# A change to a kernel

A Trainium2 kernel in raw Bass. Each change is traced through the code before it is run; then its result is given, and at the end why.

## The inputs

From the reference program:

~~~python
D_MODEL = 1024
BATCH = 1
SEQ = 512
DEPTH = 2
DEC_BATCH = 8
DEC_SEQ = 8
PAST_LEN = 4096
PAGE_SIZE = 128
N_MIXERS = 2
N_LAYERS_A = (DEPTH + 1) // 2
N_LAYERS_B = DEPTH // 2
PLE_DIM = 256
CONV_W = 4
D_RNN = 1536
N_BLOCKS_A = 6
BLOCK_A = D_RNN // N_BLOCKS_A
LRU_C = 8.0
INNER_M = 2 * D_MODEL
N_HEADS_M = 4
HEAD_DIM_M = INNER_M // N_HEADS_M
QKV_BLOCK = 4
N_QKV_BLOCKS = INNER_M // QKV_BLOCK
CHUNK_M = 64
D_FF = ((8 * D_MODEL + 3 * 256 - 1) // (3 * 256)) * 256
EPS = 1e-6
kernel_name = "hybrid_rglru_mlstm_decoder_step"
~~~

The reference program's inputs, by name, type and shape:

~~~text
x_prompt: float32 [1, 512, 1024]
x_sample: float32 [8, 8, 1024]
state_rglru_conv: float32 [1, 8, 3, 1536]
state_rglru_h: float32 [1, 8, 1536]
state_mlstm_conv: float32 [1, 8, 3, 2048]
state_mlstm_C: float32 [1, 8, 4, 512, 512]
state_mlstm_n: float32 [1, 8, 4, 512]
state_mlstm_m: float32 [1, 8, 4]
p_prompt: float32 [2, 1, 512, 256]
p_sample: float32 [2, 8, 8, 256]
norm_mix: float32 [2, 1024]
norm_ffn: float32 [2, 1024]
norm_final: float32 [1024]
rg_w_in: float32 [1, 1024, 3072]
rg_conv_w: float32 [1, 4, 1536]
rg_conv_b: float32 [1, 1536]
rg_w_r: float32 [1, 6, 256, 256]
rg_b_r: float32 [1, 1536]
rg_w_i: float32 [1, 6, 256, 256]
rg_b_i: float32 [1, 1536]
rg_lambda: float32 [1, 1536]
rg_w_out: float32 [1, 1536, 1024]
ml_w_in: float32 [1, 1024, 4096]
ml_conv_w: float32 [1, 4, 2048]
ml_conv_b: float32 [1, 2048]
ml_w_q: float32 [1, 512, 4, 4]
ml_w_k: float32 [1, 512, 4, 4]
ml_w_v: float32 [1, 512, 4, 4]
ml_w_gates: float32 [1, 6144, 8]
ml_b_gates: float32 [1, 8]
ml_norm: float32 [1, 2048]
ml_w_out: float32 [1, 2048, 1024]
ffn_w_up: float32 [2, 1024, 5632]
ffn_w_down: float32 [2, 2816, 1024]
ple_w_proj: float32 [2, 256, 1024]
ple_w_gate: float32 [2, 1024, 1024]
ple_b_gate: float32 [2, 1024]
~~~

## The kernel

This version passes the check below. Parts that the changes do not touch are left out, as marked.

~~~python
import itertools
from contextlib import ExitStack, contextmanager
import concourse.bass as bass
from concourse import mybir
F32 = mybir.dt.float32
F32R = mybir.dt.float32r
ALU = mybir.AluOpType
ACT = mybir.ActivationFunctionType
ds = bass.ds
P = 128
D_MODEL, SEQ, DEC_B, DEC_S = 1024, 512, 8, 8
N_STOK = DEC_B * DEC_S
GROUP_T = N_STOK // 2
T = SEQ + N_STOK
HALF_T = T // 2
HALF_TP = SEQ - HALF_T
D_RNN, INNER, D_FF, PLE = 1536, 2048, 2816, 256
CONV_W, TAIL = 4, 3
HEADS, HD = 4, 512
CX, CR, CI, CF = D_MODEL // P, D_RNN // P, INNER // P, D_FF // P
# ... lines 21 to 95 left out
PIECES = [(h + {"hn": -1, "next qs": 1, "next ks": 1}.get(name, 0), name.split()[-1], banks)
          for h in range(HEADS) for name, banks in head_order(h)] + [(HEADS - 1, "hn", (4,))]
BANKS = {(h, name): banks for h, name, banks in PIECES}
DONE = {(h, name): i + 1 for i, (h, name, _) in enumerate(PIECES)}
DIAG_USED = [max(DONE[h, name] for name in ("v4", "qt", "qs", "kt", "ks", "vs")) for h in range(HEADS)]
def at(h, name):
    return BANKS[h, name][0]
FREED = {(h, name, b): sum(b in banks for _, _, banks in PIECES[:i + 1])
         for i, (h, name, own) in enumerate(PIECES) for b in own}
PROBS_AT = [0, 512, 896, 1152, 1280]
TOKEN_TILES = [(i * P, min(P, T - i * P)) for i in range(-(-T // P))]
# ... lines 107 to 109 left out
        self.step, self.at, self.k, self.j, self.per = step, 0, 0, None, 0
# ... lines 111 to 134 left out
def hybrid_trunk(nc, I, O):
    ctx = ExitStack()
    with ctx:
        def sb_in(stack, name, shape, dt=F32):
            return stack.enter_context(nc.sbuf_tensor(name, shape, dt))
# ... lines 140 to 142 left out
        def sem(name, credit=0):
            s = ctx.enter_context(nc.semaphore(name))
            credits[id(s)] = credit
            return s
# ... lines 147 to 202 left out
        with ExitStack() as p1:
            above(p1, "weights1", 24)
            A_HI, A_LO = sb_in(p1, "A_HI", kb36, F32R), sb_in(p1, "A_LO", kb36, F32R)
# ... lines 206 to 222 left out
        with ExitStack() as pt:
# ... lines 224 to 227 left out
        with ExitStack() as p0:
# ... lines 229 to 243 left out
        with ExitStack() as pl:
            above(pl, "weightsl", 24 + 36)
            X_ROWS = sb_in(pl, "X_ROWS", [P, len(TOKEN_TILES), D_MODEL])
# ... lines 247 to 250 left out
        with ExitStack() as pj:
            above(pj, "weightsj", 24 + 36)
            P_PROJ = sb_in(pj, "P_PROJ", [P, CX, T])
        P_HI, P_LO = G_HI[:, CX - 2:CX, :], G_LO[:, CX - 2:CX, :]
        with ExitStack() as pf:
            above(pf, "weightsf", 24 + 70)
# ... lines 257 to 262 stand in the diff
            with ExitStack() as p2a:
                above(p2a, "inputs2", 36)
                XM_PAD = sb_in(p2a, "XM_PAD", [P, 2, WPAD + 1])
                CONV_OUT = sb_in(p2a, "CONV_OUT", [P, 2, WPAD + 1])
                GATE_W = sb_in(p2a, "GATE_W", [P, 3 * CI, 4, 8])
# ... lines 268 to 290 stand in the diff
        spare = RG_STATE_IN[:, :, :].rearrange("p c r -> p (c r)")
        rows_of = [SAMPLE_ROWS[:, :, :], spare[:, 0:3 * N_STOK].rearrange("p (k t) -> p k t", k=3)]
        KEY_SEL = spare[:, 3 * N_STOK:3 * N_STOK + 8].rearrange("p (g j) -> p g j", g=2)
# ... lines 294 to 299 stand in the diff
        psv = ps[:, :, :].rearrange("p (s m h) n -> p s m h n", s=2, m=2)
        raw_loaded = [sem(f"raw_loaded{i}") for i in range(4)]
        hi_ready = sem("hi_ready")
# ... lines 303 to 307 left out
        x_loaded = [sem(f"x_loaded{i}") for i in range(len(TOKEN_TILES))]
# ... lines 309 to 331 left out
        stored, y_stored, y_tile = sem("stored"), sem("y_stored"), [sem(f"y_tile{i}") for i in range(len(TOKEN_TILES))]
# ... lines 333 to 340 left out
        piece_done = sem("piece_done")
        bank_freed = [sem(f"bank{i}_freed") for i in range(8)]
# ... lines 343 to 345 left out
        v_stack_hi, kw_hi, k_sums = sem("v_stack_hi"), sem("kw_hi"), sem("k_sums")
        den_squared = sem("den_squared")
# ... lines 348 to 353 stand in the diff
        states_out, xf_ready = sem("states_out"), sem("xf_ready")
        G_MIX, G_FFN, C_RCW, C_RCB, C_BR, C_BI, C_LAM = 0, 16, 32, 80, 92, 104, 116
# ... lines 356 to 382 left out
        def _(sp):
# ... lines 384 to 490 left out
            with nc.allow_non_contiguous_dma(reason="small weights and gate vectors, once"):
                for i, name in enumerate(("ml_w_q", "ml_w_k", "ml_w_v")):
                    sp.dma_start(QKV_BLOCKS[:, i, 0:CI], I[name][0].rearrange("(c b) i o -> (b i) c o", c=CI)).then_inc(wqkv_loaded, 16)
                for i in range(4):
                    for m in range(3):
                        sp.dma_start(GATE_W[i:P:4, m * CI:m * CI + CI],
                                     I["ml_w_gates"][0, m * INNER:m * INNER + INNER].rearrange("(c b o) g -> b c (o g)", c=CI, o=4)
# ... lines 498 to 504 left out
            def o_job(m):
                for k in range(4):
                    slab(w_slab(ml_in, k, slice(INNER + m * 256, INNER + m * 256 + 256)))
            def load_c(n):
                slot, (u, half) = n % CSLOTS, divmod(n % (2 * UNITS), 2)
                g, kc = divmod(u, 4)
                b = 4 * g + 2 * half
                sp.wait_ge(c_stored[slot], 16 * (n // CSLOTS) + 16 * FIRST)
                sp.dma_start(C_HALVES[:, slot], I["state_mlstm_C"][0, b:b + 2, n // (2 * UNITS), kc * P:kc * P + P, :]
                             .rearrange("b p v -> p b v")).then_inc(c_loaded[slot], 16)
            def store_c(n):
                h, slot, (u, half) = n // (2 * UNITS), n % CSLOTS, divmod(n % (2 * UNITS), 2)
                g, kc = divmod(u, 4)
                b = 4 * g + 2 * half
                for bank in (4 + 2 * half, 5 + 2 * half):
# ... lines 520 to 531 stand in the diff
                    sp.wait_ge(bank_freed[bank], FREED[h - 1, name, bank])
                sp.wait_ge(piece_done, DONE[h - 1, "ds"])
                sp.dma_start(PROBS[:, 0:SEQ], ROWS_KEPT[h:h + 1, 0:SEQ].broadcast_to([P, SEQ])).then_inc(rows_spread, 16)
# ... lines 535 to 541 left out
            sp.dma_start(ROWS_KEPT[:, 0:T], MAX_ROW[:, :]).then_inc(rows_stored, 16)
            sp.dma_start(ROWS_KEPT[:, T:2 * T], EXP_ROW[:, :]).then_inc(rows_stored, 16)
            sp.dma_start(ROWS_KEPT[:, 2 * T:2 * T + N_STOK], OLD_W_ROW[:, :]).then_inc(rows_stored, 16)
            sp.wait_ge(rows_stored, 48)
            sp.dma_start(EXP_NEG_M[:, 0:SEQ], ROWS_KEPT[0:1, T:T + SEQ].broadcast_to([P, SEQ])).then_inc(rows_spread, 16)
            for h in range(HEADS):
                for v in range(2 * UNITS):
# ... lines 549 to 552 left out
                        o_job(0)
                    store_c(n)
                    if n and n - 1 + CSLOTS < HALVES:
# ... lines 556 to 563 stand in the diff
                if g:
                    for m in range(4, 8):
                        o_job(m)
                with loop(sp, 2, {lo_t: 8}) as j:
                    for m in range(2):
                        for k in range(4):
# ... lines 570 to 576 stand in the diff
                             (O["rg_h_s"].rearrange("l b d -> (l b) d"), RG_ROWS[24:32, :]),
                             (O["rg_conv_p"].rearrange("l b t d -> (l b t) d"), RG_ROWS[32:35, :]),
                             (O["rg_h_p"].rearrange("l b d -> (l b) d"), RG_ROWS[35:36, :]),
                             (O["ml_conv_s"].rearrange("l b t d -> (l b t) d"), ML_ROWS[0:24, :]),
                             (O["ml_conv_p"].rearrange("l b t d -> (l b t) d"), ML_ROWS[24:27, :]),
                             (O["ml_n_s"].rearrange("l b h (k p) -> (l b h k) p", p=P), N_ROWS[:, 0, :]),
                             (O["ml_n_p"].rearrange("l b h (k p) -> (l b h k) p", p=P), N_ROWS[0:16, 1, :])):
# ... lines 584 to 586 left out
            with nc.allow_non_contiguous_dma(reason="m, 36 numbers"):
                sp.dma_start(O["ml_m_p"].rearrange("l b h -> h (l b)"), M_OUT[:, 0:1]).then_inc(stored, 16)
                sp.dma_start(O["ml_m_s"].rearrange("l b h -> h (l b)"), M_OUT[:, 1:1 + DEC_B]).then_inc(stored, 16)
            for i, (t0, n) in enumerate(TOKEN_TILES):
                sp.wait_ge(y_tile[i], 2 if i in (0, 4) else 1)
                dst = O["y_prompt"][0, t0:t0 + n, :] if t0 < SEQ else O["y_sample"].rearrange("b t d -> (b t) d")
                sp.dma_start(dst, Y_ROWS[0:n, i, :]).then_inc(y_stored, 16)
            sp.wait_ge(stored, 16 * 10)
            sp.wait_ge(y_stored, 16 * len(TOKEN_TILES))
# ... lines 596 to 602 stand in the diff
            uses = [Tally(), Tally()]
            scans, ys = Tally(), Tally()
            phase = [0]
            def split_lo():
# ... lines 607 to 615 left out
                pool.tensor_tensor(W_LO[:, s], W_RAW[:, s], W_HI[:, s].bitcast(F32), ALU.subtract).then_inc(lo_ready, 1)
# ... lines 617 to 627 left out
            pool.memset(QKV_BLOCKS[:, :, CI:CI + 4, :], 0.0)
# ... lines 629 to 700 left out
            def g_lo(j, dst_h, dst_l, src):
                pool.tensor_tensor(dst_l[:, ds(j * 2, 2), :], src[:, :, :], dst_h[:, ds(j * 2, 2), :].bitcast(F32),
                                   ALU.subtract).then_inc(y_lo, 1)
# ... lines 704 to 772 left out
            pool.tensor_tensor(GATE_FOLD[:, 0:CI, 0:8], w[:, 0:CI], w[:, CI:2 * CI], ALU.add)
            pool.tensor_copy(GATE_FOLD[:, CI:2 * CI, 0:8], w[:, 2 * CI:3 * CI]).then_inc(et_ready, 1)
# ... lines 775 to 798 left out
            def key_tokens(h):
                bank = at(h, "ks")
                pool.wait_ge(bank_freed[bank], FREED[h, "ks", bank])
                pool.wait_ge(piece_done, DONE[h - 1, "nt"])
                for g in range(2):
                    t0 = SEQ + g * GROUP_T
                    for c in range(4):
                        ins = pool.tensor_copy(
# ... lines 807 to 812 stand in the diff
            v_stack(0)
            for h in range(HEADS):
                pool.wait_ge(exp_done, h + 1)
# ... lines 816 to 819 left out
                    key_tokens(h)
                if h + 1 < HEADS:
# ... lines 822 to 827 stand in the diff
                                   ALU.subtract).then_inc(y_lo, 1)
            misc.adv(STATE_JOBS)
# ... lines 830 to 848 left out
        def _(act):
# ... lines 850 to 858 left out
            def split_hi():
# ... lines 860 to 864 left out
                if isinstance(n, int) and n in SUM_SLABS:
# ... lines 866 to 869 left out
                    act.activation(SUM_HI[:, s], SUM_RAW[:, s], ACT.Copy).then_inc(hi_ready, 1)
# ... lines 871 to 875 left out
                act.activation(W_HI[:, s], W_RAW[:, s], ACT.Copy).then_inc(hi_ready, 1)
# ... lines 877 to 937 left out
            def xc_split(s):
# ... lines 939 to 943 left out
                act.activation(XC_HI[:, :, SEQ:T].rearrange("p m (b t) -> p m b t", b=DEC_B),
                               x[:, :, XB0:XB0 + DEC_B * SEG].rearrange("p m (b t) -> p m b t", b=DEC_B)[:, :, :, 0:DEC_S],
                               ACT.Copy).then_inc(xc_hi, 1)
# ... lines 947 to 980 left out
            def y_split(b):
                act.wait_ge(y_ready, b + 1)
                act.activation(Y_HI[:, 2 * b:2 * b + 2, :], Y_F32[:, :, :], ACT.Copy).then_inc(y_hi, 1)
# ... lines 984 to 1038 left out
            def sums_hi(layer, i):
                act.wait_ge(t_raw, 4 * layer + i + 1)
                act.activation(T_HI[:, 2 * i:2 * i + 2, :], TOKEN_SUMS[i % 2][:, :, :], ACT.Copy).then_inc(t_hi, 1)
            def first_product(layer, g, j):
                q = seven_number(layer, g, j)
                act.wait_ge(product_done, 4 * q + 1)
                act.activation(FIRST_PRODUCT[:, :], ps[:, seven_banks(g, j)[0][0], 0:HALF_T], ACT.Copy).then_inc(first_out, 1)
            def ffn(layer, gain, last_out, gh):
# ... lines 1047 to 1052 left out
                for g, (g0, gn) in enumerate(GROUPS):
                    for j in range(gn // 2):
# ... lines 1055 to 1082 left out
                        act.activation(gh[:, 2 * j:2 * j + 2, :], GATED[:, :, :], ACT.Copy).then_inc(y_hi, 1)
                    ks = gn // 2
                    lastg = g == len(GROUPS) - 1
                    if lastg:
                        act.wait_ge(misc_done, misc.adv() + FIRST)
                        act.activation(P_HI[:, :, 0:SEQ], ps[:, 0:4:2, 0:SEQ], ACT.Copy)
                        act.activation(P_HI[:, :, SEQ:T], ps[:, 1:4:2, 0:N_STOK], ACT.Copy).then_inc(pt_hi, 1)
# ... lines 1090 to 1097 left out
            def project(P_PROJ):
                for m in range(4):
# ... lines 1100 to 1103 left out
                    act.activation(pair4(P_PROJ[:, 2 * m:2 * m + 2, :]), psum4(s), ACT.Copy).then_inc(psum_freed[s], 1)
# ... lines 1105 to 1131 left out
            def last_ple(P_PROJ):
# ... lines 1133 to 1164 left out
                for i, c0 in ((0, 4 * P), (2, 0), (4, 4 * P)):
                    n = TOKEN_TILES[i][1]
                    act.wait_ge(gained, 9 + i)
                    act.activation(Y_ROWS[0:n, i, c0:], Y_ROWS[0:n, i, c0:], ACT.Copy, scale=RSTD_COLS[0:n, i:i + 1]).then_inc(y_tile[i], 1)
            ffn(0, G_FFN, A_HI, G_HI)
            ple(P_PROJ, G_MIX + 8, B_HI, 3)
            def ml_pads(n):
                if n:
                    act.wait_ge(conv_done, RG_N + n + FIRST)
                act.activation(XM_PAD[:, :, XB0:XB0 + DEC_B * SEG].rearrange("p m (b t) -> p m b t", b=DEC_B)[:, :, :, 0:TAIL],
                               ML_CONV_IN[:, 2 * n:2 * n + 2, :].rearrange("p m (b t) -> p m b t", b=DEC_B), ACT.Copy).then_inc(pads_ready, 1)
            def value(h, i):
                n, bank = TOKEN_TILES[i][1], at(h, f"v{i}")
                act.wait_ge(piece_done, DONE[h, f"v{i}"])
                act.activation(V_ROWS[0:n, i, :], ps[0:n, bank, :], ACT.Copy).then_inc(bank_freed[bank], 1)
            ml_pads(0)
            for n in range(8):
# ... lines 1182 to 1193 left out
                act.activation(ms, samples[:, :, :, TAIL:SEG], ACT.Copy).then_inc(xm_copied, 1)
                act.activation(ML_CONV_OUT[:, 2 * n:2 * n + 2, 0:24].rearrange("p m (b t) -> p m b t", b=DEC_B), samples[:, :, :, DEC_S:SEG], ACT.Copy)
                act.activation(ML_CONV_OUT[:, 2 * n:2 * n + 2, 24:27], XM_PAD[:, :, XB0 - TAIL:XB0], ACT.Copy).then_inc(tails_out, 1)
# ... lines 1197 to 1205 left out
                cp, cs = tight(XC[:, 2 * n:2 * n + 2, :])
                act.activation(cp, CONV_OUT[:, :, 0:SEQ], ACT.Silu)
                act.activation(cs, CONV_OUT[:, :, XB0:XB0 + DEC_B * SEG].rearrange("p m (b t) -> p m b t", b=DEC_B)[:, :, :, 0:DEC_S],
                               ACT.Silu).then_inc(xc_silu, 1)
            def query(h, c):
                bank = BANKS[h, "qt"][c]
                act.wait_ge(piece_done, DONE[h, "qt"])
                act.activation(Q_T[:, c, 0:SEQ], ps[:, bank, :], ACT.Copy).then_inc(bank_freed[bank], 1)
            def sample_columns(h, name, t):
                bank = at(h, name)
                act.wait_ge(piece_done, DONE[h, name])
                act.activation(t[:, :, SEQ:T], ps[:, bank, 0:4 * N_STOK].rearrange("p (c t) -> p c t", c=4), ACT.Copy)\
                    .then_inc(bank_freed[bank], 1)
            def value_stack(h):
                b0 = at(h, "vs")
                act.wait_ge(piece_done, DONE[h, "vs"])
                act.wait_ge(v_neg, 1)
                for g in range(2):
                    ins = act.activation(V_STACK[:, g, :], ps[:, b0 + g, :], ACT.Copy, scale=V_NEG[:, g, h:h + 1])
                ins.then_inc(v_stack_hi, 1)
            def key_stack(h):
                act.wait_ge(piece_done, DONE[h, "st"])
                act.wait_ge(lo_rows, 1)
                for g, bank in enumerate(BANKS[h, "st"]):
                    ins = act.activation(KW_STACK[:, g, :], ps[:, bank, :], ACT.Copy, scale=LO_ROWS[:, 0:1])
# ... lines 1231 to 1235 left out
            def weighted_keys(h):
                for i in range(4):
                    bank = at(h, f"r{i}")
# ... lines 1239 to 1244 stand in the diff
                act.activation(XC[:, 4 * h + v, 0:SEQ], ps[:, bank, :], ACT.Copy).then_inc(bank_freed[bank], 1)
            def sample_values(h, g):
                act.wait_ge(piece_done, DONE[h, f"n{g}"])
                act.activation(NUM_ROWS[:, g, :], ps[:, 0, :], ACT.Copy).then_inc(bank_freed[0], 1)
            def squares(h):
                act.wait_ge(bank_freed[at(h, "pv3")], FREED[h, "pv3", at(h, "pv3")])
                act.activation(Q_T[:, :, 0:SEQ], XC[:, 4 * h:4 * h + 4, 0:SEQ], ACT.Square).then_inc(squares_p, 1)
# ... lines 1252 to 1260 stand in the diff
                act.activation(SCALE_F[:, t0:t0 + n], SCALE_F[:, t0:t0 + n], ACT.Sqrt).then_inc(sd_ready, 1)
            def square_denominators(h):
                for name in ("den", "ds"):
                    bank = at(h, name)
                    act.wait_ge(bank_freed[bank], FREED[h, name, bank])
                act.activation(SCALE_F, DEN, ACT.Square, scale=EPS ** 0.5).then_inc(den_squared, 1)
            def prompt_normaliser(h):
                bank = at(h, "cn")
                act.wait_ge(piece_done, DONE[h, "cn"])
                act.activation(N_PROMPT[:, h, :], ps[:, bank, 0:4], ACT.Copy).then_inc(bank_freed[bank], 1)
            def sample_end(h):
# ... lines 1272 to 1275 left out
                act.wait_ge(piece_done, DONE[h, "nt"])
                act.activation(XC[:, 4 * h:4 * h + 4, SEQ:T], ps[:, bank, 0:4 * N_STOK].rearrange("p (v t) -> p v t", v=4), ACT.Copy)\
                    .then_inc(bank_freed[bank], 1)
                act.wait_ge(bank_freed[bank], FREED[h, "nt", bank])
                act.activation(N_Q[:, :, :], XC[:, 4 * h:4 * h + 4, SEQ:T], ACT.Square).then_inc(squares_s, 1)
            def gains(m):
                for c in range(2 * m, 2 * m + 2):
                    ins = act.activation(A_HI[:, c, :], X[:, c, :], ACT.Copy, scale=VECS1[:, G_MIX + 8 + c:G_MIX + 9 + c])
# ... lines 1284 to 1286 left out
            act.wait_ge(piece_done, DONE[0, "gates"])
            for hf in range(2):
                act.activation(SUMS[:, hf * HALF_T:hf * HALF_T + HALF_T], ps[:, 2 + hf, 0:HALF_T], ACT.Copy).then_inc(bank_freed[2 + hf], 1)
# ... lines 1290 to 1297 left out
            act.wait_ge(bank_freed[bank], FREED[0, "ks", bank])
            for g in range(2):
                t0 = SEQ + g * GROUP_T
                for c in range(4):
                    ins = act.activation(
# ... lines 1303 to 1308 stand in the diff
            link(act.activation(KEY_W_ROW[:, :], KEY_W_ROW[:, :], ACT.Exp))
            for g in range(2):
                ins = act.activation(
                    KEY_W_STACK[:, g, :].rearrange("p (j r t) -> p j r t", j=4, r=4)[:, :, 0:3, :],
                    KEY_W_ROW[:, SEQ + g * GROUP_T:SEQ + g * GROUP_T + GROUP_T].rearrange("p (j t) -> p j t", j=4)
                    .unsqueeze(2).broadcast_to([HEADS, 4, 3, DEC_S]), ACT.Copy)
            ins.then_inc(rows_ready, 1)
            key_stack(0)
            for h in range(HEADS):
                if h == 0:
                    bank = at(0, "sel2")
                    act.wait_ge(piece_done, DONE[0, "sel2"])
                    act.activation(SAMPLE_ROWS[:, :, :], ps[:, bank, 0:3 * N_STOK].rearrange("p (k t) -> p k t", k=3), ACT.Copy)\
# ... lines 1322 to 1324 left out
                else:
# ... lines 1326 to 1329 left out
                    value_stack(h)
                    value(h, 2)
# ... lines 1332 to 1337 stand in the diff
                        gains(1)
# ... lines 1339 to 1346 stand in the diff
                    gains(3)
                square_denominators(h)
# ... lines 1349 to 1363 left out
            for g in range(2):
# ... lines 1365 to 1368 left out
                with loop(act, 2, {**split_per(8), jobs: 8, uses[0]: 1, uses[1]: 1, blk: 2}) as j:
                    for m in range(2):
# ... lines 1371 to 1379 left out
                        act.activation(B_HI[:, ds(4 * j + 2 * m, 2), :], GATED[:, :, :], ACT.Copy).then_inc(y_hi, 1)
# ... lines 1381 to 1396 left out
        def _(dve):
# ... lines 1398 to 1403 left out
            def xn_lo(c0, gain, hi, lo):
                dve.wait_ge(xn_hi, hi_t.adv())
                if gain is None:
                    dve.tensor_tensor(lo[:, ds(c0, 2), :], X[:, ds(c0, 2), :], hi[:, ds(c0, 2), :].bitcast(F32),
                                      ALU.subtract).then_inc(xn_ready, 1)
                    return
                for m in range(2):
                    ins = dve.scalar_tensor_tensor(
                        lo[:, ds(c0 + m, 1), :], X[:, ds(c0 + m, 1), :], VECS1[:, ds(gain + c0 + m, 1)],
                        hi[:, ds(c0 + m, 1), :].bitcast(F32), ALU.mult, ALU.subtract)
                ins.then_inc(xn_ready, 1)
# ... lines 1415 to 1491 left out
            def rg_lo(s, k):
# ... lines 1493 to 1495 left out
                dve.tensor_tensor(W_LO[:, w], W_RAW[:, w], W_HI[:, w].bitcast(F32), ALU.subtract).then_inc(lo_dve, 1)
# ... lines 1497 to 1506 left out
            def rg_xc_lo(s):
# ... lines 1508 to 1512 left out
                dve.tensor_tensor(ls, xs, hs.bitcast(F32), ALU.subtract).then_inc(xc_ready, 1)
# ... lines 1514 to 1554 left out
            def rg_y_lo(b):
                dve.wait_ge(y_hi, b + 1)
                dve.tensor_tensor(Y_LO[:, 2 * b:2 * b + 2, :], Y_F32[:, :, :], Y_HI[:, 2 * b:2 * b + 2, :].bitcast(F32),
                                  ALU.subtract).then_inc(y_lo, 1)
# ... lines 1559 to 1626 left out
            def token_raw(layer, i):
# ... lines 1628 to 1632 left out
                dve.tensor_tensor(t[:, 3], x[:, 2], t[:, 1], ALU.subtract).then_inc(t_raw, 1)
            def token_lo(layer, i):
                raw = TOKEN_SUMS[i % 2][:, :, :]
                dve.wait_ge(t_hi, 4 * layer + i + 1)
                dve.tensor_tensor(T_LO[:, 2 * i:2 * i + 2, :], raw, T_HI[:, 2 * i:2 * i + 2, :].bitcast(F32),
                                  ALU.subtract).then_inc(t_ready, 1)
                dve.wait_ge(t_ready, 4 * layer + i + 1)
            def weight_sums(layer, g, j, s):
# ... lines 1641 to 1649 left out
                dve.tensor_tensor(s4, w12, s2, ALU.subtract).then_inc(sums_ready, 1)
            def sums_lo(layer, g, j, k):
                dve.wait_ge(hi_ready, seven_first(layer, g, j) + k + 1)
                dve.tensor_tensor(W_LO[:, k], W_RAW[:, k], W_HI[:, k].bitcast(F32), ALU.subtract)
                dve.tensor_tensor(SUM_LO[:, k], SUM_RAW[:, k], SUM_HI[:, k].bitcast(F32), ALU.subtract).then_inc(lo_dve, 1)
# ... lines 1655 to 1845 left out
            def key(h, c):
                bank = BANKS[h, "kt"][c]
                dve.wait_ge(piece_done, DONE[h, "kt"])
# ... lines 1849 to 1856 left out
            for c in range(2, 4):
                bank = BANKS[0, "qt"][c]
                dve.wait_ge(piece_done, DONE[0, "qt"])
# ... lines 1860 to 1862 left out
            dve.wait_ge(piece_done, DONE[0, "gate_rows"])
# ... lines 1864 to 1868 left out
            dve.wait_ge(bank_freed[2], FREED[0, "gate_rows", 2])
# ... lines 1870 to 1885 left out
            dve.tensor_tensor(b8(KEY_W_ROW[:, SEQ:T]), b8(A_ROW[:, SEQ:T]), bc8(MAX_ROW[:, SEQ + DEC_S - 1:T:DEC_S]),
                              ALU.subtract).then_inc(t1_ready, 1)
            dve.tensor_scalar(HEAD_SEL[:, :], ONES[0:HEADS, :], IDENT[0:HEADS, 0:1], None, ALU.mult).then_inc(sel_ready, 1)
            def square_mean(h, name, c0, t0, n):
                bank = at(h, name)
                dve.wait_ge(piece_done, DONE[h, name])
                dve.wait_ge(den_squared, h + 1)
                scale = SCALE_F[:, t0:t0 + n]
                dve.scalar_tensor_tensor(scale, ps[:, bank, c0:c0 + n], 1.0 / HD, scale, ALU.mult, ALU.add).then_inc(bank_freed[bank], 1)
# ... lines 1895 to 1902 left out
            def decay_exponents(h):
                if h == 0:
                    bank = at(0, "sel0")
                    dve.wait_ge(piece_done, DONE[0, "sel0"])
# ... lines 1907 to 1910 left out
                    dve.wait_ge(bank_freed[bank], FREED[h, "sel0", bank])
                    dve.wait_ge(bank_freed[at(0, "sel2")], FREED[h, "sel2", at(0, "sel2")])
# ... lines 1913 to 1921 left out
            def old_queries(h):
                bank = at(h, "qs")
                dve.wait_ge(bank_freed[bank], FREED[h, "qs", bank])
# ... lines 1925 to 1936 left out
            def scores(h, name, i, c0):
                bank = at(h, name)
                dve.wait_ge(piece_done, DONE[h, name])
# ... lines 1940 to 1950 left out
            def update(h, u):
                g, kc = divmod(u, 4)
                dve.wait_ge(piece_done, DONE[h, f"u{u}"])
# ... lines 1954 to 1958 left out
            def key_sums(h):
                for i in range(4):
                    bank = at(h, f"r{i}")
                    dve.wait_ge(bank_freed[bank], FREED[h, f"r{i}", bank])
                link(dve.tensor_tensor(SUMS[:, 0:SEQ], K_WEIGHTED[:, 0, :], K_WEIGHTED[:, 1, :], ALU.add))
                link(dve.tensor_tensor(SUMS[:, 0:SEQ], SUMS[:, 0:SEQ], K_WEIGHTED[:, 2, :], ALU.add))
                dve.tensor_tensor(SUMS[:, 0:SEQ], SUMS[:, 0:SEQ], K_WEIGHTED[:, 3, :], ALU.add).then_inc(k_sums, 1)
# ... lines 1966 to 1970 left out
            def sample_denominators(h):
                bank = at(h, "ds")
                dve.wait_ge(piece_done, DONE[h, "ds"])
# ... lines 1974 to 1978 left out
                dve.wait_ge(bank_freed[bank], FREED[h, "ds", bank])
            def prompt_denominators(h):
# ... lines 1981 to 1983 left out
                dve.wait_ge(piece_done, DONE[h, "den"])
                link(dve.scalar_tensor_tensor(DEN[:, 0:SEQ], ps[:, bank, :], -1.0, EXP_NEG_M[:, 0:SEQ], ALU.mult, ALU.max))
                dve.tensor_tensor(DEN[:, 0:SEQ], ps[:, bank, :], DEN[:, 0:SEQ], ALU.max).then_inc(bank_freed[bank], 1)
                dve.wait_ge(bank_freed[bank], FREED[h, "den", bank])
            bank = at(0, "cols")
            dve.wait_ge(piece_done, DONE[0, "cols"])
# ... lines 1990 to 1992 left out
            dve.wait_ge(bank_freed[bank], FREED[0, "cols", bank])
            dve.wait_ge(lo_rows, 1)
            dve.tensor_scalar(V_NEG[:, :, :], KEY_WEIGHTS[:, :, :], LO_ROWS[:, 1:2], None, ALU.mult).then_inc(v_neg, 1)
            for h in range(HEADS):
# ... lines 1997 to 2006 left out
                else:
                    add_squares(h - 1, N_Q[:, :, :], squares_s, sums_s)
# ... lines 2009 to 2020 left out
                    if h == HEADS - 1:
                        xn_lo(0, G_MIX + 8, A_HI, A_LO)
# ... lines 2023 to 2029 left out
                update(h, 5)
                square_mean(h, "hp", 0, 0, SEQ)
# ... lines 2032 to 2043 stand in the diff
            def states():
                for s, srcs in ((0, ((RG_ROWS[:, :].rearrange("p (b n) -> p b n", b=3), ps[0:36, 0:3, :]),
                                     (N_ROWS[:, 0, :], ps[:, 3, 0:P]), (N_ROWS[0:16, 1, :], ps[0:16, 3, P:2 * P]))),
                                (1, ((ML_ROWS[:, :].rearrange("p (b n) -> p b n", b=4), ps[0:27, 4:8, :]),))):
                    dve.wait_ge(misc_done, misc.adv() + FIRST)
# ... lines 2049 to 2055 stand in the diff
                    dve.nop().then_inc(psum_freed[s], 1)
            for g in range(2):
                if g:
# ... lines 2059 to 2076 left out
                with loop(dve, 2, {jobs: 8, uses[0]: 1, uses[1]: 1, **({hi_t: 2, sq_sum: 2} if g else {})}) as j:
                    for m in range(2):
                        add_to_x(4, m, 4 * j + 2 * m, bool(g))
                        if g:
                            xn_lo(4 * j + 2 * m, G_FFN + 8, A_HI, A_LO)
                            add_squares_of_x()
            ffn(1, A_HI, A_LO)
            last_ple(P_PROJ)
        @block.tensor
        def _(pe):
# ... lines 2087 to 2370 left out
            def take(h, name):
                for b in BANKS[h, name]:
                    if FREED[h, name, b] > 1:
                        pe.wait_ge(bank_freed[b], FREED[h, name, b] - 1)
            def done(h, name, ins):
                taken[0] += 1
                assert DONE[h, name] == taken[0], (h, name)
                ins.then_inc(piece_done, 1)
# ... lines 2379 to 2444 left out
            def first_scores(h):
                for name in ("qt", "kt"):
                    for bank in BANKS[h, name]:
                        pe.wait_ge(bank_freed[bank], FREED[h, name, bank])
# ... lines 2449 to 2454 left out
            def scores_2s(h):
# ... lines 2456 to 2458 left out
                for name in ("qs", "ks"):
                    pe.wait_ge(bank_freed[at(h, name)], FREED[h, name, at(h, name)])
# ... lines 2461 to 2463 left out
            def unit(h, u):
                g, kc = divmod(u, 4)
# ... lines 2466 to 2470 left out
                for half in range(2):
                    pe.wait_ge(c_loaded[(n + half) % CSLOTS], 16 * ((n + half) // CSLOTS + 1))
# ... lines 2473 to 2477 left out
                if u == 0:
                    for name in ("st", "vs"):
                        for bank in BANKS[h, name]:
                            pe.wait_ge(bank_freed[bank], FREED[h, name, bank])
# ... lines 2482 to 2486 left out
            def weighted(h, v, between=None):
                bank = at(h, f"pv{v}")
                if v == 0:
                    for name in ("sc0", "sc13", "sc2s"):
                        pe.wait_ge(bank_freed[at(h, name)], FREED[h, name, at(h, name)])
                take(h, f"pv{v}")
                for i in range(4):
                    ins = pe.matmul(ps[:, bank, i * P:SEQ], V_ROWS[:, i, v * P:v * P + P], PROBS[:, PROBS_AT[i]:PROBS_AT[i + 1]],
# ... lines 2495 to 2504 left out
            def sample_sums(h, part):
                bank = at(h, "ds")
                if part == 0:
# ... lines 2508 to 2510 left out
                    for c in range(4):
                        pe.matmul(ps[:, bank, 0:N_STOK], ONES[:, :], N_Q[:, c, :], start=False, stop=c == 3)
                else:
                    for kb in range(2 * part - 2, 2 * part):
                        for g in range(2):
                            c0 = N_STOK + 8 * kb + 4 * g
                            ins = pe.matmul(ps[:, bank, c0:c0 + 4], KW_STACK[:, g, kb * P:kb * P + P].bitcast(F32), KEY_SEL[:, g, :],
# ... lines 2518 to 2530 stand in the diff
                take(h, "cn")
                pe.wait_ge(k_sums, h + 1)
                for kc in range(4):
                    ins = pe.matmul(ps[:, bank, kc:kc + 1], SUMS[:, kc * P:kc * P + P], ONES[:, 0:1], start=True, stop=True)
                done(h, "cn", ins)
            def state_and_numerators(h):
                bank, nbank = at(h, "cp3"), at(h, "nt")
# ... lines 2538 to 2544 stand in the diff
                        take(h, "nt")
                        pe.wait_ge(bank_freed[0], FREED[h, "n1", 0])
                    c0 = v * N_STOK
                    pe.matmul(ps[:, nbank, c0:c0 + N_STOK], V_ROWS[0:N_STOK, 4, v * P:v * P + P], own_probs[h % 2], start=True, stop=False, skip_group_check=True)
# ... lines 2549 to 2561 left out
            gates(XM, CI, (0, 4, 8), xm_copied)
# ... lines 2563 to 2565 left out
            gates(XM, CI, (12,), xm_copied)
# ... lines 2567 to 2639 left out
            def states():
                use(0)
                pe.wait_ge(bank_freed[at(HEADS - 1, "ds")], FREED[HEADS - 1, "ds", at(HEADS - 1, "ds")])
                pe.wait_ge(bank_freed[at(HEADS - 1, "cn")], FREED[HEADS - 1, "cn", at(HEADS - 1, "cn")])
# ... lines 2644 to 2652 left out
            for g in range(2):
                if g:
                    states()
                if g == 0:
                    for b in range(4):
                        pe.wait_ge(bank_freed[b], max(n for (_, _, at), n in FREED.items() if at == b))
                    job(0, 4, chunks(A_HI, A_LO), lambda i: pe.wait_ge(xn_ready, 16 + i + 1), hi_first=True)
                    square_sum(HEADS - 1, "hn", HALF_T, N_STOK, N_Q[:, 0, :], sums_s)
                    pe.wait_ge(bank_freed[7], FREED[HEADS - 1, "u7", 7])
# ... lines 2662 to 2685 left out
    arrays, ins, outs = {}, {}, {}
# ... lines 2687 to 2689 left out
        ins[name] = nc.dram_tensor(f"in_{name}_dram", a.shape, _mybir.dt.from_np(a.dtype), kind="ExternalInput").ap()
# ... lines 2691 to 2695 left out
~~~

## The check

Each version is built for the chip and then run in the instruction-level simulator with its race detector on. The run must end, and the outputs must be finite and agree with the reference within bounds. A version can fail by a data race, a semaphore race, a deadlock, NaN or inf, wrong values, a read of memory that it has not written, or a refusal by the build. The simulator fills memory that was never written with NaN and refuses most reads of bytes that still belong to an earlier tile.

## Change 1, to the kernel above

~~~diff
--- before.py
+++ after.py
@@ -257,6 +257,8 @@
             Y_ROWS = sb_in(pf, "Y_ROWS", [P, len(TOKEN_TILES), D_MODEL])
         with ExitStack() as p2:
             above(p2, "weights2", 24)
+            with ExitStack() as p2h:
+                V_HI = sb_in(p2h, "V_HI", [P, CI, T], F32R)
             XM_XC = sb_in(p2, "XM_XC", [P, 2 * CI, T])
             XM = XM_XC[:, 0:CI, :]
             XC = XM_XC[:, CI:2 * CI, :]
@@ -268,23 +270,30 @@
                 GATE_FOLD = sb_in(p2a, "GATE_FOLD", [P, 2 * CI, 32])
             K_T = sb_in(p2, "K_T", [P, 4, T])
             Q_T = sb_in(p2, "Q_T", [P, 4, T])
+            with ExitStack() as p2v:
+                V_LO = sb_in(p2v, "V_LO", [P, len(TOKEN_TILES), HD], F32R)
             V_ROWS = sb_in(p2, "V_ROWS", [P, len(TOKEN_TILES), HD])
             V_STACK = sb_in(p2, "V_STACK", [P, 2, HD], F32R)
             V_TOKENS = sb_in(p2, "V_TOKENS", [P, 2, 4, P])
+            with ExitStack() as p2k:
+                K_LO = sb_in(p2k, "K_LO", [P, 4, HD], F32R)
             K_WEIGHTED = sb_in(p2, "K_WEIGHTED", [P, 4, HD])
             KW_STACK = sb_in(p2, "KW_STACK", [P, 2, HD], F32R)
             PROBS = sb_in(p2, "PROBS", [P, PROBS_AT[-1]])
-            C_PROMPT = sb_in(p2, "C_PROMPT", [P, 4, HD])
+            C_PROMPT = sb_in(p2, "C_PROMPT", [P, 2, HD])
+            N_Q = sb_in(p2, "N_Q", [P, 4, N_STOK])
+            HEAD_SEL = sb_in(p2, "HEAD_SEL", [HEADS, P])
+            with ExitStack() as p2r:
+                sb_in(p2r, "run_rows_room", [P, T])
+                EXP_ROW = sb_in(p2r, "EXP_ROW", [HEADS, T])
+                MAX_ROW = sb_in(p2r, "MAX_ROW", [HEADS, T])
+            K_HI = sb_in(p2, "K_HI", [P, 4, HD], F32R)
             QKV_DIAG = sb_in(p2, "QKV_DIAG", [P, 3, 4, P])
             K_TOKENS = sb_in(p2, "K_TOKENS", [P, 2, 4, P])
             PROBS_S = sb_in(p2, "PROBS_S", [N_STOK, N_STOK])
-            EXP_ROW = sb_in(p2, "EXP_ROW", [HEADS, T])
-            MAX_ROW = sb_in(p2, "MAX_ROW", [HEADS, T])
             OLD_W_ROW = sb_in(p2, "OLD_W_ROW", [HEADS, N_STOK])
-            HEAD_SEL = sb_in(p2, "HEAD_SEL", [HEADS, P])
             SAMPLE_ROWS = sb_in(p2, "SAMPLE_ROWS", [P, 3, N_STOK])
             Q_OLD = sb_in(p2, "Q_OLD", [P, 4, DEC_B, 32])
-            N_Q = sb_in(p2, "N_Q", [P, 4, N_STOK])
             SUMS = sb_in(p2, "SUMS", [P, T])
         NUM_ROWS = K_TOKENS[:, :, :, :].rearrange("p g c n -> p g (c n)")
         EXP_NEG_M, DEN, SCALE_F = SQUARE_SUM[:, 0, :], SQUARE_SUM[:, 1, :], SQUARES[:, 1, :]
@@ -294,6 +303,8 @@
         own_probs = [PROBS_S[:, :], spare[0:N_STOK, 3 * N_STOK + 8:4 * N_STOK + 8]]
         V_NEG = LO_BITS
         ROWS_KEPT = nc.dram_tensor("rows_kept", [HEADS, 2 * T + N_STOK], F32).ap()
+        def v_hi(h, i):
+            return V_HI[:, 4 * h + i, 0:SEQ]
         def old_w(h):
             return rows_of[h % 2][:, 2, :]
         ps = ctx.enter_context(nc.psum_tensor("ps", [P, 8, 512], F32))
@@ -348,6 +359,7 @@
         v_neg, rows_stored, rows_spread = sem("v_neg"), sem("rows_stored"), sem("rows_spread")
         squares_p, squares_s, sums_p, sums_s = sem("squares_p"), sem("squares_s"), sem("sums_p"), sem("sums_s")
         cp_stored = [sem("cp_stored0"), sem("cp_stored1")]
+        v_high, k_high, v_low, k_low = sem("v_high"), sem("k_high"), sem("v_low"), sem("k_low")
         c_loaded = [sem(f"c_loaded{i}") for i in range(CSLOTS)]
         c_stored = [sem(f"c_stored{i}", 16 * FIRST) for i in range(CSLOTS)]
         sd_ready, h_done = sem("sd_ready"), sem("h_done")
@@ -520,12 +532,10 @@
                     sp.wait_ge(bank_freed[bank], FREED[h, f"u{u}", bank])
                 sp.dma_start(O["ml_C_s"][0, b:b + 2, h, kc * P:kc * P + P, :].rearrange("b p v -> p b v"),
                              C_HALVES[:, slot]).then_inc(c_stored[slot], 16)
-            def store_cp(h, half):
-                for kc in (2 * half, 2 * half + 1):
-                    bank = BANKS[h, f"cp{kc}"][0]
-                    sp.wait_ge(bank_freed[bank], FREED[h, f"cp{kc}", bank])
-                sp.dma_start(O["ml_C_p"][0, 0, h, 256 * half:256 * half + 256, :].rearrange("(k p) v -> p k v", p=P),
-                             C_PROMPT[:, 2 * half:2 * half + 2, :]).then_inc(cp_stored[half], 16)
+            def store_cp(h, kc):
+                bank = BANKS[h, f"cp{kc}"][0]
+                sp.wait_ge(bank_freed[bank], FREED[h, f"cp{kc}", bank])
+                sp.dma_start(O["ml_C_p"][0, 0, h, P * kc:P * kc + P, :], C_PROMPT[:, kc % 2, :]).then_inc(cp_stored[kc % 2], 16)
             def spread_rows(h):
                 for name in ("den", "ds"):
                     bank = at(h - 1, name)
@@ -556,8 +566,9 @@
                         load_c(n - 1 + CSLOTS)
                     if v == 11 and h + 1 < HEADS:
                         spread_rows(h + 1)
-                store_cp(h, 0)
-                store_cp(h, 1)
+                    if v in (10, 12, 14):
+                        store_cp(h, v // 2 - 5)
+                store_cp(h, 3)
             for m in range(1, 4):
                 o_job(m)
             for g in range(2):
@@ -570,7 +581,7 @@
                             slab(w_slab(ml_out, 4 * g + k, ds(j * 512 + m * 256, 256)))
             load_p(1, h_done, 2 * HEADS)
             for half in range(2):
-                sp.wait_ge(cp_stored[half], 16 * HEADS)
+                sp.wait_ge(cp_stored[half], 32 * HEADS)
             sp.dma_start(GAIN_ROW[:, :], I["norm_final"].rearrange("(o d) -> o d", o=1).broadcast_to([P, D_MODEL])).then_inc(gain_loaded, 16)
             sp.wait_ge(states_out, 4)
             for dst, src in ((O["rg_conv_s"].rearrange("l b t d -> (l b t) d"), RG_ROWS[0:24, :]),
@@ -596,7 +607,7 @@
             for slot in range(CSLOTS):
                 sp.wait_ge(c_stored[slot], 16 * len(range(slot, HALVES, CSLOTS)) + 16 * FIRST)
             for half in range(2):
-                sp.wait_ge(cp_stored[half], 16 * HEADS)
+                sp.wait_ge(cp_stored[half], 32 * HEADS)
         @block.gpsimd
         def _(pool):
             slabs, step, conv_t, sq_t, misc = Tally(), Tally(), Tally(), Tally(), Tally()
@@ -807,6 +818,17 @@
                             K_TOKENS[:, g, c, :].rearrange("p (j r t) -> p j r t", j=4, r=4),
                             K_T[:, c, t0:t0 + GROUP_T].rearrange("p (j t) -> p j t", j=4).unsqueeze(2).broadcast_to([P, 4, 4, DEC_S]))
                 ins.then_inc(k_stack_in, 1)
+            def keys_lo(h):
+                pool.wait_ge(k_sums, h + 1)
+                for i in range(4):
+                    pool.wait_ge(k_high, 4 * h + i + 1)
+                    ins = pool.tensor_tensor(K_LO[:, i, :], K_LO[:, i, :].bitcast(F32), K_HI[:, i, :].bitcast(F32), ALU.subtract)
+                ins.then_inc(k_low, 1)
+            def values_lo(h):
+                pool.wait_ge(v_high, h + 1)
+                pool.wait_ge(piece_done, DONE[h, "pv3"])
+                for i in range(4):
+                    pool.tensor_tensor(V_LO[:, i, :], V_LO[:, i, :].bitcast(F32), v_hi(h, i).bitcast(F32), ALU.subtract).then_inc(v_low, 1)
             blocks(0)
             pool.wait_ge(xm_copied, 2)
             pool.wait_ge(slab_used, slabs.now() + 2 * RING)
@@ -822,6 +844,8 @@
                     pool.wait_ge(piece_done, DIAG_USED[h])
                     blocks(h + 1)
                     v_stack(h + 1)
+                keys_lo(h)
+                values_lo(h)
             def small_lo(j, dst_h, dst_l):
                 pool.wait_ge(y_hi, ys.adv())
                 pool.tensor_tensor(dst_l[:, ds(j, 2), :], GATED[:, :, :], dst_h[:, ds(j, 2), :].bitcast(F32),
@@ -1239,6 +1263,16 @@
                     act.wait_ge(piece_done, DONE[h, f"r{i}"])
                     act.activation(K_WEIGHTED[:, i, :], ps[:, bank, :], ACT.Copy, scale=KEY_COLS[:, i, h + 4:h + 5])\
                         .then_inc(bank_freed[bank], 1)
+            def values_hi(h):
+                for i in range(4):
+                    bank = at(h, f"v{i}")
+                    act.wait_ge(bank_freed[bank], FREED[h, f"v{i}", bank])
+                    ins = act.activation(v_hi(h, i), V_ROWS[:, i, :], ACT.Copy)
+                ins.then_inc(v_high, 1)
+            def key_hi(h, i):
+                bank = at(h, f"r{i}")
+                act.wait_ge(bank_freed[bank], FREED[h, f"r{i}", bank])
+                act.activation(K_HI[:, i, :], K_WEIGHTED[:, i, :], ACT.Copy).then_inc(k_high, 1)
             def prompt_values(h, v):
                 bank = at(h, f"pv{v}")
                 act.wait_ge(piece_done, DONE[h, f"pv{v}"])
@@ -1252,9 +1286,9 @@
             def prompt_state(h, kc):
                 bank = at(h, f"cp{kc}")
                 act.wait_ge(piece_done, DONE[h, f"cp{kc}"])
-                if h:
-                    act.wait_ge(cp_stored[kc // 2], 16 * h)
-                act.activation(C_PROMPT[:, kc, :], ps[:, bank, :], ACT.Copy).then_inc(bank_freed[bank], 1)
+                if h or kc > 1:
+                    act.wait_ge(cp_stored[kc % 2], 32 * h + 16 * (kc // 2))
+                act.activation(C_PROMPT[:, kc % 2, :], ps[:, bank, :], ACT.Copy).then_inc(bank_freed[bank], 1)
             def root_mean(h, name, t0, n):
                 bank = at(h, name)
                 act.wait_ge(bank_freed[bank], FREED[h, name, bank])
@@ -1303,6 +1337,7 @@
                         K_TOKENS[:, g, c, :].rearrange("p (j r t) -> p j r t", j=4, r=4),
                         K_T[:, c, t0:t0 + GROUP_T].rearrange("p (j t) -> p j t", j=4).unsqueeze(2).broadcast_to([P, 4, 4, DEC_S]), ACT.Copy)
             ins.then_inc(k_stack_in, 1)
+            values_hi(0)
             act.wait_ge(t1_ready, 1)
             act.activation(EXP_ROW[:, :], M_ROW[:, :], ACT.Exp, scale=-1.0)
             act.activation(OLD_W_ROW[:, :], OLD_W_ROW[:, :], ACT.Exp)
@@ -1332,6 +1367,7 @@
                     key_stack(h)
                     value(h, 3)
                     value(h, 4)
+                    values_hi(h)
                     root_mean(h - 1, "hn", SEQ, N_STOK)
                     if h == HEADS - 1:
                         gains(0)
@@ -1339,8 +1375,11 @@
                 weighted_keys(h)
                 if h == HEADS - 1:
                     gains(2)
+                if h == 0:
+                    act.wait_ge(rows_stored, 48)
                 for v in range(4):
                     prompt_values(h, v)
+                    key_hi(h, v)
                 sample_values(h, 0)
                 squares(h)
                 if h == HEADS - 1:
@@ -2032,12 +2071,12 @@
                 if h == HEADS - 1:
                     xn_lo(2, G_MIX + 8, A_HI, A_LO)
                 update(h, 6)
-                if h == HEADS - 1:
-                    xn_lo(4, G_MIX + 8, A_HI, A_LO)
                 update(h, 7)
                 if h + 1 < HEADS:
                     decay_exponents(h + 1)
                 else:
+                    dve.wait_ge(piece_done, DONE[h, "cp3"])
+                    xn_lo(4, G_MIX + 8, A_HI, A_LO)
                     xn_lo(6, G_MIX + 8, A_HI, A_LO)
                 normalise(h, 0, SEQ, 2 * h + 1)
             add_squares(HEADS - 1, N_Q[:, :, :], squares_s, sums_s)
@@ -2049,7 +2088,7 @@
                     uses[s].adv()
                     for dst, src in srcs:
                         for half in range(2):
-                            dve.wait_ge(cp_stored[half], 16 * HEADS)
+                            dve.wait_ge(cp_stored[half], 32 * HEADS)
                         dve.tensor_copy(dst, src).then_inc(states_out, 1)
                     so[0] += len(srcs)
                     dve.wait_ge(states_out, so[0])
@@ -2518,13 +2557,30 @@
                                             start=True, stop=True)
                     if part == 2:
                         done(h, "ds", ins)
+            def state_passes(h, kc, i, bank, parts):
+                keys = slice(kc * P, kc * P + P)
+                for part in parts:
+                    k, v = ((K_HI[:, i, keys], v_hi(h, i)), (K_LO[:, i, keys], v_hi(h, i)),
+                            (K_HI[:, i, keys], V_LO[:, i, :]))[part]
+                    ins = pe.matmul(ps[:, bank, :], k, v, start=i == 0 and part == 0, stop=i == 3 and part == 2)
+                return ins
             def prompt_state(h, kc, between=None):
                 bank = at(h, f"cp{kc}")
+                if kc == 0:
+                    pe.wait_ge(v_high, h + 1)
+                    pe.wait_ge(k_high, 4 * h + 4)
                 take(h, f"cp{kc}")
                 for i in range(4):
-                    ins = pe.matmul(ps[:, bank, :], K_WEIGHTED[:, i, kc * P:kc * P + P], V_ROWS[:, i, :], start=i == 0, stop=i == 3)
+                    ins = state_passes(h, kc, i, bank, (0, 1, 2) if kc else (0,))
                     if between and i < 3:
                         between(i)
+                if kc == 0:
+                    pe.wait_ge(k_low, h + 1)
+                    for i in range(4):
+                        state_passes(h, 0, i, bank, (1,))
+                    for i in range(4):
+                        pe.wait_ge(v_low, 4 * h + i + 1)
+                        ins = state_passes(h, 0, i, bank, (2,))
                 done(h, f"cp{kc}", ins)
             def prompt_sums(h):
                 bank = at(h, "cn")
@@ -2538,7 +2594,7 @@
                 take(h, "cp3")
                 own = IDENT[:, :].rearrange("p (j x) -> p j x", j=4)[:, :, 0:DEC_S]
                 for v in range(4):
-                    ins = pe.matmul(ps[:, bank, :], K_WEIGHTED[:, v, 3 * P:4 * P], V_ROWS[:, v, :], start=v == 0, stop=v == 3)
+                    ins = state_passes(h, 3, v, bank, (0, 1, 2))
                     if v == 3:
                         done(h, "cp3", ins)
                     if v == 0:
~~~

### Trace

1. Hunks in order.
- Allocation: V_HI (F32R, [P,16,T]) in a closed scope over XM_XC; V_LO (F32R) over V_ROWS; K_LO (F32R) over K_WEIGHTED; C_PROMPT shrinks to [P,2,HD]; N_Q and HEAD_SEL move up; EXP_ROW and MAX_ROW go in a closed scope behind a [P,T] pad; K_HI (F32R) lies over that scope.
- `v_hi(h, i)` = `V_HI[:, 4h+i, 0:SEQ]`; new semaphores v_high, k_high, v_low, k_low.
- SP: `store_cp` stores one kc per DMA, from slot kc%2, at v = 10, 12, 14 and after the loop; the final waits become 32*HEADS.
- Pool: `keys_lo`, `values_lo` write K_LO, V_LO once per head.
- ACT: `values_hi`, `key_hi`, new cp_stored wait, `rows_stored` wait at h == 0.
- DVE: `xn_lo(4)` moves behind `DONE[h, "cp3"]`; the `states` wait becomes 128.
- PE: the cp0..cp3 groups become three float32r passes.

2. Aliases. A closed scope frees its bytes, so the next tensor starts at the same address. V_HI is 16·576·4 = 36864 bytes and covers XM = `XM_XC[:, 0:CI]`. V_LO is 5·512·4 = 10240 bytes, equal to V_ROWS. K_LO is 8192 bytes, equal to K_WEIGHTED. The p2r scope holds pad 0..2304, EXP_ROW 2304..4608 and MAX_ROW 4608..6912; K_HI's 8192 bytes cover all three. Net space: C_PROMPT −4096, two rows −4608, K_HI +8192, about −512 bytes. The p2r peak lies inside K_HI, so the total shrinks.

3. First access under the name K_LO. The writer of those bytes is `act.activation(K_WEIGHTED[:, i, :], ps[:, bank, :], ...)`. The new instruction is `pool.tensor_tensor(K_LO[:, i, :], K_LO[:, i, :].bitcast(F32), K_HI[:, i, :].bitcast(F32), ALU.subtract)`. Who writes K_LO, under that name, before this read? K_LO is new in the diff, so every use is printed: this line and the PE operand in `state_passes`. At h = 0, i = 0 the input `K_LO[:, 0, :].bitcast(F32)` reads 2048 bytes per partition last written as K_WEIGHTED. The bitcast changes the dtype and keeps the tensor. The waits `k_sums >= 1` and `k_high >= 1` order it after the K_WEIGHTED write, so it is no race, but the bytes still belong to K_WEIGHTED. The check refuses most reads of bytes that still belong to an earlier tile, and this read is one, on every schedule.

4. The same question for V_LO. `pool.tensor_tensor(V_LO[:, i, :], V_LO[:, i, :].bitcast(F32), v_hi(h, i).bitcast(F32), ...)` reads bytes that `value(h, i)` wrote as `V_ROWS[0:n, i, :]`. No instruction writes V_LO first. It is a second fault of the same kind, issued after `keys_lo(0)` and gated on `DONE[0, "pv3"]`. The existing lo lines differ: `W_LO = W_RAW - W_HI` reads the source under its writer's name.

5. V_HI over XM. `values_hi(0)` writes chunks 0..3, columns 0:512, then PE and Pool read them as V_HI after `v_high >= h+1`: written before read under one name. Do XM's readers finish first? It waits `bank_freed` for v0..v3, so those PE pieces have completed. At h = 0 it follows the wait on `FREED[0, "ks"]`; for h ≥ 1 it follows `value(h, 4)` and `value_stack(h)`. The bodies of the PE pieces that read XM (gates, v4) and of Pool's `v_stack` are left out, so the order against them cannot be fixed here. Columns 512:576 of XM, the sample tokens, are untouched.

6. K_HI over the rows. `key_hi(0, v)` comes after `act.wait_ge(rows_stored, 48)`; three DMAs of 16 make 48, which covers the SP reads of MAX_ROW and EXP_ROW. `key_hi(0, 0)` writes bytes 0..2048, pad only; i = 1 reaches EXP_ROW, i = 2 MAX_ROW. DVE's read of MAX_ROW raises t1_ready, which ACT waited on earlier. ACT's own write of EXP_ROW is covered by the DMA that rows_stored counts. Other readers of the two rows, if any, lie in omitted lines. For h ≥ 1, K_HI's previous readers are cp(h−1), whose piece_done ACT awaited in `prompt_state`, and `keys_lo(h−1)`, whose k_low PE awaited before finishing cp0.

7. In-place hazards. K_LO replaces K_WEIGHTED: the readers are `key_sums` (k_sums, incremented on its last add) and `key_hi` (k_high = 4h+i+1: 1..4 at h = 0, 13..16 at h = 3). Both are awaited. V_LO replaces V_ROWS tiles 0..3: the readers are `weighted` (pv3 done, matmuls complete in program order per the Trainium skill, "TensorE: Matmul & The Clock Gate") and `values_hi` (v_high). The nt matmul reads tile 4, which `values_lo` leaves alone. `value(h+1, i)` rewriting V_ROWS must follow cp3(h); the piece order in `head_order` is left out.

8. C_PROMPT slots. Each slot gets two stores per head, so 32 per head and 128 at the end, matching `32 * HEADS`. ACT waits `32h + 16(kc//2)`: h = 0, kc = 2 needs 16, from store_cp(0,0) at v = 10 (10//2−5 = 0); kc = 3 needs 16 on slot 1, from v = 12. At h = 1, kc = 0 needs 32; at h = 3, kc = 3 needs 112, seven earlier stores on slot 1. Each store waits for its ACT copy, which waits for the prior store, so one DMA per semaphore is in flight and the waits are unambiguous.

9. Cycles. PE's cp0 waits k_high ≥ 4h+4, k_low, v_low. k_high needs r0..r3 and pv0..pv3; k_low needs k_sums, which needs r pieces freed; v_low needs pv3. SP's store_cp(h,0) at v = 10 blocks the later `load_c` calls until cp0 is copied; store_c(10) before it needs u5. Whether cp0..cp2 precede the units those loads feed depends on `head_order`, which is left out. Pool's `blocks(h+1)` and `v_stack(h+1)` precede `keys_lo(h)`, gated on `DIAG_USED[h]`, projection pieces of head h. No cycle follows from the printed lines.

10. Accumulation. For kc = 0 the order is four part-0 matmuls, four part-1, four part-2; `start` only at i = 0, part 0, `stop` at i = 3, part 2. Each writes the full bank [128, 512], one bank. The bank used by `between` is left out. In `state_and_numerators` the interleaved nt matmuls target `nbank`. Both operands are F32R in every pass. The sum hi·hi + lo·hi + hi·lo drops only lo·lo.

11. Operands. Pool touches SBUF only; its inputs are bitcast to F32 and its output is F32R, the form of `g_lo`. ACT copies F32 into F32R as in `split_hi`. Pool's four ops per call write disjoint i and each core stays on its own partitions. DVE's moved `xn_lo(4)` now follows cp3 of the last head, which delays its A_LO write; it needs `xn_hi` from `gains(2)`, issued earlier on ACT.

12. Weighing. Steps 3 and 4 give reads under the names K_LO and V_LO of bytes last written as K_WEIGHTED and V_ROWS, certain on every schedule. The possible race on XM and the possible deadlock through SP rest on omitted lines and rank lower. The forecast is that the run stops at `keys_lo(0)`, i = 0, on a read of bytes that still hold another tile's data.

Verdict before the run: it reads memory that it has not written, or goes out of bounds (chance of passing: 17 in 100).

### Result

The version read memory that it had not written, or went out of bounds.

~~~text
RuntimeError: Attempt to read data for sbuf tensor K_LO (id: 118) accessed memory that's potentially conflicting with
  - K_WEIGHTED (line 139, 
~~~

## Trying a fix

Steps 3 and 4 found this fault. The message names `K_LO` as the tensor read and `K_WEIGHTED` as the conflicting owner, allocated at line 139; the rest is cut. A repair must read each source under its writer's name: `K_WEIGHTED` in `keys_lo`, `V_ROWS` in `values_lo`.

~~~diff
--- before.py
+++ after.py
@@ -823,5 +823,5 @@
                 for i in range(4):
                     pool.wait_ge(k_high, 4 * h + i + 1)
-                    ins = pool.tensor_tensor(K_LO[:, i, :], K_LO[:, i, :].bitcast(F32), K_HI[:, i, :].bitcast(F32), ALU.subtract)
+                    ins = pool.tensor_tensor(K_LO[:, i, :], K_WEIGHTED[:, i, :], K_HI[:, i, :].bitcast(F32), ALU.subtract)
                 ins.then_inc(k_low, 1)
             def values_lo(h):
@@ -829,5 +829,5 @@
                 pool.wait_ge(piece_done, DONE[h, "pv3"])
                 for i in range(4):
-                    pool.tensor_tensor(V_LO[:, i, :], V_LO[:, i, :].bitcast(F32), v_hi(h, i).bitcast(F32), ALU.subtract).then_inc(v_low, 1)
+                    pool.tensor_tensor(V_LO[:, i, :], V_ROWS[:, i, :], v_hi(h, i).bitcast(F32), ALU.subtract).then_inc(v_low, 1)
             blocks(0)
             pool.wait_ge(xm_copied, 2)
~~~

Each subtraction now reads 2048 bytes per partition under the name that wrote them, and its output takes over exactly those bytes, so tile i + 1 still belongs to its writer. Addresses, waits, counts and space stay as they were. The patch adds no ordering risk. What remains is what the first fault may have hidden: a late reader of `XM` or of the two rows, or a wait cycle through SP, all resting on left-out lines. These weigh less than the certain fault now closed. Chance of passing: 82 in 100.

The patched version passed the check.

The run confirms that both reads pass under `K_WEIGHTED` and `V_ROWS`; the `V_ROWS` hunk was not tested alone, and the patched version was not run on a chip. The instructions still read and write the same bytes behind the same waits, so the patch corrects the names the check follows and leaves the data path as it was. It gives up no overlap and no part of the change. The late readers and the wait cycle through SP that the forecast feared rested on left-out lines.

## Why change 1 failed

The rule that decides the case comes from the check: most reads under one tensor's name of bytes that belong to an earlier tensor are refused, and the read in `keys_lo` is one. Before the change, PE read the key and value rows directly under the names that ACT had written. By the code only the checker objects, since the same bytes are read either way, behind the same waits. On a chip: not run.

The trace in hindsight. Step 3 decided it: it found no writer under the new name before the read in `keys_lo` and ruled out a race through `k_sums` and `k_high`. Step 4's second read is mended by the same patch; that it fails alone is not run. Steps 5, 6, 7, 9 and 10 rested in part on left-out lines (XM's readers, other readers of `EXP_ROW` and `MAX_ROW`, `head_order`, the bank of `between`). The patched version changes only the two Pool reads, so those doubts are settled for the simulator: no race on XM or `V_ROWS`, no deadlock through `store_cp`, values within bounds.

To carry over. When a change lays a new SBUF tensor over an existing one through a closed scope, check for each read under the new name that an instruction has written those bytes under that name first. An in-place step must read through the name that last wrote the bytes; `bitcast` changes the dtype, not the tensor.
